# Six-bank ring for the first head's row-maximum units, and a regrouped projection order in the merge stage

A Trainium2 kernel in raw Bass, reviewed for correctness before it was run.

## The reference

~~~python
import jax, jax.numpy as jnp
from jax import lax
import numpy as np
D_MODEL = 1024
BATCH = 1
SEQ = 2048
DEPTH = 1
DEC_BATCH = 1
DEC_SEQ = 32
PAST_LEN = 2048
CHUNK = 64
CONV_DIM = D_MODEL // 2
CONV_W = 3
N_HEADS = 8
HEAD_DIM = 64
ATT_DIM = N_HEADS * HEAD_DIM
QBLOCK = 128
FORGET_BIAS = 2.0
LN_EPS = 1e-5
ALPHA = (2.0 * DEPTH) ** 0.25
BETA = (8.0 * DEPTH) ** -0.25
IN_COLS = 4 * CONV_DIM + 3 * ATT_DIM + N_HEADS + ATT_DIM + 2 * D_MODEL
kernel_name = "hybrid_shortconv_fox_stream_step"
def _split_points():
    sizes = [CONV_DIM] * 4 + [ATT_DIM] * 3 + [N_HEADS, ATT_DIM]
    pts, acc = [], 0
    for s in sizes:
        acc += s
        pts.append(acc)
    return pts
def _layer_norm(x, g, b):
    xf = x.astype(jnp.float32)
    mu = jnp.mean(xf, axis=-1, keepdims=True)
    var = jnp.mean(jnp.square(xf - mu), axis=-1, keepdims=True)
    y = (xf - mu) * lax.rsqrt(var + LN_EPS) * g.astype(jnp.float32) + b.astype(jnp.float32)
    return y.astype(x.dtype)
def _fox_attention(q, k, v, cq, ck, q_offset):
    b, tq, h, dh = q.shape
    tk = k.shape[1]
    qb = min(QBLOCK, tq)
    nb = tq // qb
    scale = dh ** -0.5
    q_blocks = q.reshape(b, nb, qb, h, dh).swapaxes(0, 1)
    cq_blocks = cq.reshape(b, nb, qb, h).swapaxes(0, 1)
    q_pos = (q_offset + jnp.arange(tq, dtype=jnp.int32)).reshape(nb, qb)
    k_pos = jnp.arange(tk, dtype=jnp.int32)
    ck_t = ck.swapaxes(1, 2)
    def one_block(args):
        qblk, cblk, pblk = args
        logits = jnp.einsum('bqhd,bkhd->bhqk', qblk, k, preferred_element_type=jnp.float32) * scale
        logits = logits + cblk.swapaxes(1, 2)[..., None] - ck_t[:, :, None, :]
        mask = k_pos[None, :] <= pblk[:, None]
        logits = jnp.where(mask, logits, -jnp.inf)
        probs = jax.nn.softmax(logits, axis=-1)
        return jnp.einsum('bhqk,bkhd->bqhd', probs.astype(v.dtype), v)
    out = lax.map(one_block, (q_blocks, cq_blocks, q_pos))
    return out.swapaxes(0, 1).reshape(b, tq, h, dh)
def _trunk_layer(x, w_in, b_f, conv_w, w_proj_a, w_proj_b, w_out, ln_g, ln_b,
                 conv_prev, past_k, past_v, past_logf):
    bsz, t, _ = x.shape
    proj = x @ w_in
    x_a, gate_b, gate_c, z_a, q, k, v, f_logit, z_b, merge = jnp.split(proj, _split_points(), axis=-1)
    u = gate_c * x_a
    if conv_prev is None:
        conv_prev = jnp.zeros((bsz, CONV_W - 1, CONV_DIM), u.dtype)
    full = jnp.concatenate([conv_prev.astype(u.dtype), u], axis=1)
    conv = sum(full[:, i:i + t] * conv_w[i] for i in range(CONV_W))
    y_a = gate_b * conv * jax.nn.silu(z_a)
    new_conv = full[:, -(CONV_W - 1):]
    q = q.reshape(bsz, t, N_HEADS, HEAD_DIM)
    k = k.reshape(bsz, t, N_HEADS, HEAD_DIM)
    v = v.reshape(bsz, t, N_HEADS, HEAD_DIM)
    logf = jax.nn.log_sigmoid(f_logit.astype(jnp.float32) + b_f.astype(jnp.float32))
    if past_k is None:
        c_new = jnp.cumsum(logf, axis=1)
        keys, vals, ck, offset = k, v, c_new, 0
    else:
        c_past = jnp.cumsum(past_logf.astype(jnp.float32), axis=1)
        c_new = c_past[:, -1:] + jnp.cumsum(logf, axis=1)
        keys = jnp.concatenate([past_k.astype(k.dtype), k], axis=1)
        vals = jnp.concatenate([past_v.astype(v.dtype), v], axis=1)
        ck = jnp.concatenate([c_past, c_new], axis=1)
        offset = past_k.shape[1]
    att = _fox_attention(q, keys, vals, c_new, ck, offset).reshape(bsz, t, ATT_DIM)
    y_b = att * jax.nn.silu(z_b)
    g = jax.nn.sigmoid(merge)
    g_a, g_b = g[..., :D_MODEL], g[..., D_MODEL:]
    mixed = g_a * (y_a @ w_proj_a) + g_b * (y_b @ w_proj_b)
    sub = mixed @ w_out
    y = _layer_norm(ALPHA * x + sub, ln_g, ln_b)
    return y, k, v, logf.astype(x.dtype), new_conv
def _run_trunk(x, ln_in_g, ln_in_b, w_in, b_f, conv_w, w_proj_a, w_proj_b, w_out, ln_g, ln_b,
               cache_k=None, cache_v=None, cache_logf=None, state_conv=None):
    h = _layer_norm(x, ln_in_g, ln_in_b)
    ks, vs, lfs, cs = [], [], [], []
    for l in range(DEPTH):
        has_past = cache_k is not None
        h, k, v, lf, cv = _trunk_layer(
            h, w_in[l], b_f[l], conv_w[l], w_proj_a[l], w_proj_b[l], w_out[l], ln_g[l], ln_b[l],
            state_conv[l] if has_past else None,
            cache_k[l] if has_past else None,
            cache_v[l] if has_past else None,
            cache_logf[l] if has_past else None)
        ks.append(k); vs.append(v); lfs.append(lf); cs.append(cv)
    return h, jnp.stack(ks), jnp.stack(vs), jnp.stack(lfs), jnp.stack(cs)
def setup_inputs(seed: int = 0) -> dict:
    key = jax.random.key(seed)
    ks = jax.random.split(key, 18)
    n = jax.random.normal
    f32 = jnp.float32
    return {
        "x_prompt": n(ks[0], (BATCH, SEQ, D_MODEL), f32),
        "x_sample": n(ks[1], (DEC_BATCH, DEC_SEQ, D_MODEL), f32),
        "cache_k": n(ks[2], (DEPTH, DEC_BATCH, PAST_LEN, N_HEADS, HEAD_DIM), f32),
        "cache_v": n(ks[3], (DEPTH, DEC_BATCH, PAST_LEN, N_HEADS, HEAD_DIM), f32),
        "cache_logf": jax.nn.log_sigmoid(FORGET_BIAS + n(ks[4], (DEPTH, DEC_BATCH, PAST_LEN, N_HEADS), f32)),
        "state_conv": n(ks[5], (DEPTH, DEC_BATCH, CONV_W - 1, CONV_DIM), f32),
        "ln_in_g": 1.0 + 0.02 * n(ks[6], (D_MODEL,), f32),
        "ln_in_b": 0.02 * n(ks[7], (D_MODEL,), f32),
        "w_in": n(ks[8], (DEPTH, D_MODEL, IN_COLS), f32) * D_MODEL ** -0.5,
        "b_f": FORGET_BIAS + 0.1 * n(ks[9], (DEPTH, N_HEADS), f32),
        "conv_w": n(ks[10], (DEPTH, CONV_W, CONV_DIM), f32) * CONV_W ** -0.5,
        "w_proj_a": n(ks[11], (DEPTH, CONV_DIM, D_MODEL), f32) * (CONV_DIM ** -0.5 * BETA),
        "w_proj_b": n(ks[12], (DEPTH, ATT_DIM, D_MODEL), f32) * (ATT_DIM ** -0.5 * BETA),
        "w_out": n(ks[13], (DEPTH, D_MODEL, D_MODEL), f32) * (D_MODEL ** -0.5 * BETA),
        "ln_g": 1.0 + 0.02 * n(ks[14], (DEPTH, D_MODEL), f32),
        "ln_b": 0.02 * n(ks[15], (DEPTH, D_MODEL), f32),
    }
def reference(x_prompt, x_sample, cache_k, cache_v, cache_logf, state_conv,
              ln_in_g, ln_in_b, w_in, b_f, conv_w, w_proj_a, w_proj_b, w_out, ln_g, ln_b):
    y_prompt, k_prompt, v_prompt, logf_prompt, conv_prompt = _run_trunk(
        x_prompt, ln_in_g, ln_in_b, w_in, b_f, conv_w, w_proj_a, w_proj_b, w_out, ln_g, ln_b)
    y_sample, k_sample, v_sample, logf_sample, conv_sample = _run_trunk(
        x_sample, ln_in_g, ln_in_b, w_in, b_f, conv_w, w_proj_a, w_proj_b, w_out, ln_g, ln_b,
        cache_k, cache_v, cache_logf, state_conv)
    return (y_prompt, y_sample, k_prompt, v_prompt, logf_prompt, conv_prompt,
            k_sample, v_sample, logf_sample, conv_sample)
_drawn_inputs = setup_inputs
def setup_inputs(seed=0):
    import zlib
    import numpy as np
    out = dict(_drawn_inputs(seed))
    spreads = {}
    factors = {'cache_k': 6.839,
     'cache_v': 5.028,
     'cache_logf': 8.0,
     'state_conv': 4.178,
     'ln_g': 2.875,
     'ln_b': 2.865}
    for name, (base, spread) in spreads.items():
        noise = np.random.default_rng([zlib.crc32(name.encode()), seed]).standard_normal(out[name].shape)
        drawn = base * np.exp(spread * noise) if base else spread * noise
        out[name] = __import__('jax').numpy.asarray(drawn.astype(out[name].dtype))
    for name, factor in factors.items():
        out[name] = (out[name] * factor).astype(out[name].dtype)
    return out
~~~

## The kernel before

This version passed the check below.

Parts that the change does not touch are left out, as marked.

~~~python
from contextlib import ExitStack
import concourse.bass as bass
from concourse import mybir
F32 = mybir.dt.float32
F32R = mybir.dt.float32r
BF16 = mybir.dt.bfloat16
ALU = mybir.AluOpType
ACT = mybir.ActivationFunctionType
AX_X = mybir.AxisListType.X
P = 128
D = 1024
KT = D // P
SEQ = 2048
DEC = 32
PAST = 2048
T = SEQ + DEC
CH = 416
NCH = T // CH
SUB = CH // 4
TAIL = SEQ - (NCH - 1) * CH
H = 8
HD = 64
ATT = H * HD
CONV = 512
CW = 3
NB = SEQ // P
QW = 512
NQ = SEQ // QW
EPS = 1e-5
ALPHA = 2.0 ** 0.25
SCALE = HD ** -0.5
MASKED = -1e30
CKW = SEQ + PAST + DEC
N_TILES = 48
def build(nc, x_prompt, x_sample, cache_k, cache_v, cache_logf, state_conv, ln_in, w_tiles, w_f, b_f,
# ... lines 36 to 43 left out
    def dram(name, shape):
        return nc.dram_tensor(name, shape, F32, kind="Internal").ap()
# ... lines 46 to 54 left out
    with ExitStack() as ctx:
        hT_hi = ctx.enter_context(nc.sbuf_tensor("hT_hi", [P, KT, T], F32R))
        hT_lo = ctx.enter_context(nc.sbuf_tensor("hT_lo", [P, KT, T], F32R))
        input_norm(nc, held, s, hT_hi, hT_lo, x_prompt, x_sample, ln_in, ident)
        first_w = (ctx.enter_context(nc.sbuf_tensor("w0", [P, KT, P], F32)),
                   *(ctx.enter_context(nc.sbuf_tensor(n, [P, KT, P], F32R)) for n in ("w0_hi", "w0_lo")))
# ... lines 61 to 69 left out
def tools(nc, ctx, held, tag):
    def sb(name, shape, dt=F32):
        return ctx.enter_context(nc.sbuf_tensor(f"{tag}_{name}", shape, dt))
    def pb(name, shape=(P, 512), dt=F32):
        return ctx.enter_context(nc.psum_tensor(f"{tag}_{name}", list(shape), dt))
    def sem(name):
        held.append(nc.alloc_semaphore(name=f"{tag}_{name}"))
# ... lines 77 to 84 left out
def input_norm(nc, held, s, hT_hi, hT_lo, x_prompt, x_sample, ln_in, ident):
    with ExitStack() as ctx:
# ... lines 87 to 107 left out
        N = NB + 1
# ... lines 109 to 255 left out
def forget_gates(nc, held, s, hT_hi, hT_lo, first_w, first_tile, w_f, b_f, cache_logf, ident, logf_prompt, logf_sample):
    with ExitStack() as ctx:
# ... lines 258 to 287 left out
        def _(sp):
# ... lines 289 to 294 left out
            for i, (_, _, cols) in enumerate(parts):
                sp.wait_ge(lo_done, (1, 1 + NCH)[i])
                for a, b, at in cols:
                    sp.dma_start(ck[0, :, at:at + b - a], hi[:, a:b].bitcast(F32)).then_inc(out_ck, 16)
                    sp.dma_start(ck[1, :, at:at + b - a], lo[:, a:b].bitcast(F32)).then_inc(out_ck, 16)
                    n += 32
                sp.wait_ge(out_ck, n)
# ... lines 302 to 316 left out
        def _(dve):
            dve.wait_ge(loaded, 64)
            dve.wait_ge(zeroed, 3)
            dve.tensor_copy(wf_hi[:, :, 0:H], wf[:, :, :]).then_inc(w_hi, 1)
            dve.wait_ge(w_hi, 1)
            dve.tensor_tensor(wf_lo[:, :, 0:H], wf[:, :, :], wf_hi[:, :, 0:H].bitcast(F32), ALU.subtract)\
               .then_inc(w_lo, 1)
            for q in range(4):
                dve.wait_ge(past_turned, q + 1)
# ... lines 326 to 365 left out
        def _(act):
            act.wait_ge(tile_in, 16)
            act.activation(first_w[1][:, :, :], first_w[0][:, :, :], ACT.Copy).then_inc(tile_hi, 1)
            def sums_high(n):
                tok = slice(n * CH, (n + 1) * CH)
                act.wait_ge(summed, n + 1)
                if n == 0:
                    act.wait_ge(out_ck, 32)
                act.activation(hi[:, tok], cum[:, tok], ACT.Copy, scale=-8.0).then_inc(hi_done, 1)
            for n in range(NCH):
                tok = slice(n * CH, (n + 1) * CH)
                act.wait_ge(proj_done, n + 1)
                act.activation(logf[:, tok], proj[n][0:H, 0:CH], ACT.Identity, bias=bias[:, :]).then_inc(z_done, 1)
                act.wait_ge(z_done, n + 1)
                act.activation(cum[:, tok], logf[:, tok], ACT.Abs).then_inc(soft, 1)
                act.wait_ge(soft, 2 * n + 1)
                act.activation(cum[:, tok], cum[:, tok], ACT.Exp, scale=-1.0).then_inc(soft, 1)
                if n == 2:
                    act.wait_ge(past_summed, 1)
                    act.activation(hi[:, 0:PAST], cum_past[:, :], ACT.Copy, scale=-8.0).then_inc(past_hi, 1)
            act.wait_ge(soft, 2 * NCH)
            for n in range(NCH + 2):
                if n < NCH:
                    tok = slice(n * CH, (n + 1) * CH)
                    act.activation(cum[:, tok], cum[:, tok], ACT.Ln, bias=1.0).then_inc(logged, 1)
                if n >= 2:
                    sums_high(n - 2)
        @block.tensor
        def _(pe):
            pe.wait_ge(loaded, 64)
            pe.wait_ge(w_lo, 1)
            for n in range(NCH):
                tok = slice(n * CH, (n + 1) * CH)
                project(pe, proj[n][:, 0:CH], [(wf_hi[:, k, :], wf_lo[:, k, :], hT_hi[:, k, tok], hT_lo[:, k, tok])
                                               for k in range(KT)]).then_inc(proj_done, 1)
                if n == 0:
                    for q in range(4):
# ... lines 403 to 411 left out
            last.then_inc(rows_turned, 1)
def project(pe, out, parts):
    for i, (w_hi, w_lo, x_hi, x_lo) in enumerate(parts):
        pe.matmul(out, w_hi, x_hi, start=(i == 0), stop=False)
# ... lines 416 to 418 left out
def projections(nc, held, s, hT_hi, hT_lo, first_w, w_tiles, conv_w, state_conv, ident,
                k_prompt, v_prompt, k_sample, v_sample, conv_prompt, conv_sample):
    with ExitStack() as ctx:
# ... lines 422 to 427 left out
        GAP = SEQ + CW - 1
        U = sb("u", [P, T + 2 * (CW - 1)])
# ... lines 430 to 457 left out
        def _(sp):
# ... lines 459 to 466 left out
            def next_w(t, b):
                wait(w_lo_done, t + 1)
                sp.dma_start(w[b][:, :, :], w_tiles[bass.ds(t + 2, 1)].rearrange("a p k n -> (a p) k n"))\
                  .then_inc(w_in[b], 16)
# ... lines 471 to 552 left out
        def _(pe):
            def chunk(t, b, n):
                if n == 0:
                    pe.wait_ge(w_lo_done, t + 1)
                pe.wait_ge(bank_free[n], t + 1)
                project(pe, bank[n][:, 0:CH], [(w_hi[b][:, k, :], w_lo[b][:, k, :], hT_hi[:, k, toks(n)],
                                                hT_lo[:, k, toks(n)]) for k in range(KT)]).then_inc(proj_done, 1)
            def turn(j, b, n):
                if b == 0:
# ... lines 562 to 589 left out
        def _(pool):
            def low_w(t, b):
                pool.wait_ge(w_hi_done, t + 1)
                pool.tensor_tensor(w_lo[b][:, :, :], w[b][:, :, :], w_hi[b][:, :, :].bitcast(F32), ALU.subtract).then_inc(w_lo_done, 1)
            pool.sem_inc(w_lo_done, 1)
            low_w(1, 1)
# ... lines 596 to 599 left out
        def _(act):
            def high_w(t, b):
                act.wait_ge(w_in[b], 8 * t + 16 - 8 * b)
                act.wait_ge(proj_done, 5 * t - 5)
                act.activation(w_hi[b][:, :, :], w[b][:, :, :], ACT.Copy).then_inc(w_hi_done, 1)
            def through(t, n, a, func):
                act.wait_ge(proj_done, 5 * t + n + 1)
                act.wait_ge(a_out[n % 2], left(a, n))
                to = out_a[:, n % 2, 0:CH]
# ... lines 609 to 611 left out
            def keep_full(t, c, n, done):
                act.wait_ge(proj_done, 5 * t + n + 1)
                act.wait_ge(turned, 5 * c + n + 1 if n == 0 else 5 * c + n)
                return act.activation(full_t[:, n % 2, :], bank[n][:, 0:CH], ACT.Copy).then_inc(done, 1)
            def rows_c(c, n):
                act.wait_ge(turned, 5 * c + n + 2)
# ... lines 618 to 627 left out
            act.wait_ge(w_in[1], 16)
            act.activation(w_hi[1][:, :, :], w[1][:, :, :], ACT.Copy).then_inc(w_hi_done, 1)
            with act.Fori(0, 4) as j:
                for n in range(NCH):
                    act.wait_ge(proj_done, 20 * j + n + 1)
                    act.wait_ge(gated, 5 * j + n + 1)
                    act.activation(xa[:, toks(n)], bank[n][:, 0:CH], ACT.Copy).then_inc(bank_free[n], 1)
                high_w(4 * j + 2, 0)
                high_w(4 * j + 3, 1)
                for n in range(NCH):
                    act.wait_ge(proj_done, 20 * j + 10 + n + 1)
                    act.activation(xa[:, toks(n)], bank[n][:, 0:CH], ACT.Silu).then_inc(bank_free[n], 1)
                high_w(4 * j + 4, 0)
                for n in range(NCH):
                    if n < 2:
                        act.wait_ge(bank_free[0], 4 * j + 3)
                    else:
                        act.wait_ge(b_done, 5 * j + n - 1)
                    act.wait_ge(gated, 5 * j + n + 6)
                    act.wait_ge(a_out[n % 2], left(j, n))
                    act.activation(out_a[:, n % 2, 0:CH], full_t[:, n % 2, :], ACT.Copy).then_inc(a_done, 1)
# ... lines 649 to 698 left out
        def _(dve):
            dve.memset(U[:, 0:CW - 1], 0.0).then_inc(edges, 1)
            dve.wait_ge(edges, 1)
            dve.wait_ge(const_in, 32)
            def low(n, a, b, src, rows, width):
                dve.wait_ge(a_done, 5 * a + n + 1)
                dve.wait_ge(b_out[n % 2], left(b, n))
                return dve.tensor_tensor(out_b[0:rows, n % 2, 0:width], src,
                                         out_a[0:rows, n % 2, 0:width].bitcast(F32), ALU.subtract)
            with dve.Fori(0, 4) as j:
# ... lines 709 to 711 left out
                for n in range(NCH):
                    dve.wait_ge(proj_done, 5 * t + n + 1)
                    for to, col in spans(n, CW - 1):
                        last = dve.tensor_tensor(U[:, to], bank[n][:, col], xa[:, toks(n)][:, col], ALU.mult)
# ... lines 716 to 718 left out
                dve.wait_ge(state_in, 16 * j + 16)
                dve.wait_ge(gated, 5 * j + 5)
                L = T + CW - 1
                tap = cw[:, bass.ds(j, 1), :].rearrange("p j w -> p (j w)")
# ... lines 723 to 728 left out
                for n in range(NCH + 1):
                    if n < NCH:
                        dve.wait_ge(proj_done, 5 * (t + 2) + n + 1)
                        if n >= 2:
                            dve.wait_ge(b_done, 5 * j + n - 1)
# ... lines 734 to 737 left out
                        dve.tensor_tensor(full_t[:, n % 2, :], full_t[:, n % 2, :], xa[:, toks(n)], ALU.mult)\
                           .then_inc(gated, 1)
                    if n:
                        low(n - 1, j, j, full_t[:, (n - 1) % 2, :], P, CH).then_inc(b_done, 1)
            with dve.Fori(0, 4) as j:
                for n in range(NCH):
                    low(n, 4 + 2 * j, 4 + 2 * j, bank[n][:, 0:CH], P, CH).then_inc(bank_free[n], 1)
                for n in range(NCH):
                    low(n, 5 + 2 * j, 5 + 2 * j, turn_bank[0:SUB, :], SUB, 4 * P).then_inc(b_done, 1)
            with dve.Fori(0, 4) as j:
                for n in range(NCH):
                    low(n, 12 + j, 12 + j, bank[n][:, 0:CH], P, CH).then_inc(bank_free[n], 1)
def prompt_attention(nc, held, s, ident, causal):
    with ExitStack() as ctx:
        sb, pb, sem = tools(nc, ctx, held, "at")
        HR = HD + 4
# ... lines 754 to 762 left out
        RING = 4
        p = sb("p", [P, RING, QW])
        p_hi = sb("p_hi", [P, RING, QW], F32R)
        p_lo = sb("p_lo", [P, RING, QW], F32R)
        eye = sb("eye", [P, P])
        mask = sb("mask", [P, P])
        eye_b = sb("eye_b", [P, P], BF16)
        mask_b = sb("mask_b", [P, P], BF16)
        piece_max = sb("piece_max", [P, NB, NQ])
        row_max = sb("row_max", [P, NB])
        neg_max = sb("neg_max", [P, 2 * NB], F32R)
        neg_rows = sb("neg_rows", [2 * NB, P])
        y = sb("y", [HD + 1, 2, SEQ])
        sums = sb("sums", [P, NB])
        rcp = sb("rcp", [P, NB])
        rcp_all = sb("rcp_all", [HD, SEQ])
        y_hi = sb("y_hi", [HD, 2, QW], F32R)
        y_lo = sb("y_lo", [HD, 2, QW], F32R)
        s_bank = [pb(f"s{i}") for i in range(RING)]
        o_bank = [pb(f"o{i}") for i in range(2)]
        m_bank = [pb(f"m{i}") for i in range(2)]
        const_in, ones_set, q2_set, consts = sem("const_in"), sem("ones_set"), sem("q2_set"), sem("consts")
        main_in = [sem(f"main_in{i}") for i in range(2)]
        max_in = [sem(f"max_in{i}") for i in range(2)]
        m_in = [sem(f"m_in{i}") for i in range(2)]
        s_done = sem("s_done")
        p_done = sem("p_done")
        lo_dve, lo_pool = sem("lo_dve"), sem("lo_pool")
        pv_done = sem("pv_done")
        unit_done = sem("unit_done")
        unit_read = sem("unit_read")
        maxed, split, turned, rows_done = sem("maxed"), sem("split"), sem("turned"), sem("rows_done")
        o_read = sem("o_read")
        sum_out, sums_in, rcp_done, rcp_out, rcp_in = (
            sem("sum_out"), sem("sums_in"), sem("rcp_done"), sem("rcp_out"), sem("rcp_in"))
        zb_in = [sem(f"zb_in{i}") for i in range(2)]
        y_scaled = sem("y_scaled")
        y_gated, yh_done, yl_done = sem("y_gated"), sem("yh_done"), sem("yl_done")
        y_out = [sem(f"y_out{i}") for i in range(2)]
        sp_passed = sem("sp_passed")
        steps = [(q, kb) for q in range(NQ) for kb in range(4 * q + 4)]
        NS = len(steps)
        ends = [steps.index((q, 4 * q + 3)) for q in range(NQ)]
        units = [(i, c) for i in range(NB) for c in range(i // 4 + 1)]
        NU = len(units)
        LEAD = 3
        POOLS = 4
        def step_units(st):
            return range(min(NU, st * 4 // 3), min(NU, (st + 1) * 4 // 3))
        INVERT = 9
        FINISH = {20 + 4 * q + x + x // 2: (q, x) for x in range(3) for q in range(NQ)}
        FINISH_LOW = {st + 5: q for st, (q, x) in FINISH.items() if x == 0}
        TURN = 31
# ... lines 816 to 927 left out
        def _(pe):
            def scores(h, b, st):
# ... lines 930 to 936 left out
                pe.wait_ge(p_done, NS * h + st + 1)
                bank = s_bank[st % RING]
                diagonal = kb >= 4 * q
                pe.matmul(bank[:, cols], ks[:, b, keys], qs[:, b, asked], start=True, stop=False)
                last = pe.matmul(bank[:, cols], k2[:, b, keys], q2[:, b, asked], start=False, stop=not diagonal)
                if diagonal:
                    last = pe.matmul(bank[:, d * P:(d + 1) * P], eye_b[:, :], mask_b[:, :], start=False, stop=True)
                last.then_inc(s_done, 1)
            def values(h, b, st):
                q, kb = steps[st]
                d = max(0, kb - 4 * q)
                cols = slice(d * P, QW)
                if kb == 0:
                    pe.wait_ge(o_read, NQ * h + q + 1)
                pe.wait_ge(*low_value(h, st))
                r = st % RING
                o = o_bank[q % 2][:, cols]
                pe.matmul(o, v_hi[:, b, kb, :], p_hi[:, r, cols], start=(kb == 0), stop=False)
                pe.matmul(o, v_hi[:, b, kb, :], p_lo[:, r, cols], start=False, stop=False)
                pe.matmul(o, v_lo[:, b, kb, :], p_hi[:, r, cols], start=False, stop=(kb == 4 * q + 3))\
                  .then_inc(pv_done, 1)
            def unit(h, b, u):
                i, c = units[u]
                end = min((c + 1) * QW, (i + 1) * P)
                width = end - c * QW
                if u == 0:
                    pe.wait_ge(max_in[b], used(h, b, 48))
                    if not isinstance(h, int) or h:
                        pe.wait_ge(rows_done, h)
                pe.wait_ge(unit_read, NU * h + u + 1)
                bank = m_bank[u % 2]
                last = pe.matmul(bank[:, 0:width], qm[0:HD + 2, b, i * P:(i + 1) * P], km[0:HD + 2, b, c * QW:end],
                                 start=True, stop=(c < i // 4))
                if c == i // 4:
                    last = pe.matmul(bank[:, width - P:width], mask_b[:, :], eye_b[:, :], start=False, stop=True)
                last.then_inc(unit_done, 1)
            def turn(h):
                pe.wait_ge(split, h + 1)
                pe.transpose(m_bank[0][0:2 * NB, 0:P], neg_max[:, :].bitcast(F32), eye[:, :]).then_inc(turned, 1)
            def head(h, b, more=True, ahead=True):
                for st in range(NS):
                    if st + LEAD < NS:
                        scores(h, b, st + LEAD)
                    elif ahead:
                        scores(h + 1, 1 - b, st + LEAD - NS)
                    if more:
                        for u in step_units(st):
                            unit(h + 1, 1 - b, u)
                        if st == TURN:
                            turn(h + 1)
                    values(h, b, st)
            pe.wait_ge(consts, 2)
            pe.wait_ge(ones_set, 5)
            for u in range(NU):
                unit(0, 0, u)
            turn(0)
            for st in range(LEAD):
                scores(0, 0, st)
            with pe.Fori(0, H // 2 - 1) as i:
                head(2 * i, 0)
                head(2 * i + 1, 1)
            head(H - 2, 0)
            head(H - 1, 1, False, False)
        @block.scalar
        def _(act):
            act.sem_inc(p_done, RING)
            act.sem_inc(pv_done, RING)
            act.sem_inc(unit_read, 2)
            act.sem_inc(o_read, 2)
            def probs(h, st):
                q, kb = steps[st]
                cols = slice(max(0, kb - 4 * q) * P, QW)
                r = st % RING
                act.wait_ge(s_done, NS * h + st + 1)
                act.wait_ge(pv_done, NS * h + st + 1)
                act.activation(p[:, r, cols], s_bank[r][:, cols], ACT.Exp, scale=SCALE)
                act.activation(p_hi[:, r, cols], s_bank[r][:, cols], ACT.Exp, scale=SCALE).then_inc(p_done, 1)
            def copy_rows(h, b):
                act.wait_ge(turned, h + 1)
                if not isinstance(h, int) or h:
                    act.wait_ge(m_in[1 - b], used(h - 1, 1 - b, 32))
                act.activation(neg_rows[:, :], m_bank[0][0:2 * NB, 0:P], ACT.Copy).then_inc(rows_done, 1)
            def head(h, b, more=True):
                for st in range(NS):
# ... lines 1021 to 1038 left out
                upper(H - 1, 1, q)
        @block.vector
        def _(dve):
            for t in (qm, k2):
                dve.memset(t[HD:HR, :, :].bitcast(F32), 1.0).then_inc(ones_set, 1)
            dve.wait_ge(const_in, 32)
            dve.tensor_copy(eye_b[:, :], eye[:, :]).then_inc(consts, 1)
            dve.tensor_copy(mask_b[:, :], mask[:, :]).then_inc(consts, 1)
            scale, gate, lower = finishing(dve)
            def low(h, st):
                if st % POOLS == POOLS - 1:
                    return
                q, kb = steps[st]
                cols = slice(max(0, kb - 4 * q) * P, QW)
                r = st % RING
                dve.wait_ge(p_done, NS * h + st + 1 + RING)
                dve.tensor_tensor(p_lo[:, r, cols], p[:, r, cols], p_hi[:, r, cols].bitcast(F32), ALU.subtract)\
                   .then_inc(lo_dve, 1)
            def unit(h, u):
                i, c = units[u]
                width = min((c + 1) * QW, (i + 1) * P) - c * QW
                dve.wait_ge(unit_done, NU * h + u + 1)
                dve.tensor_reduce(piece_max[:, i, c:c + 1], m_bank[u % 2][:, 0:width], AX_X, ALU.max)\
                   .then_inc(unit_read, 1)
            def whole_max(h):
                dve.wait_ge(unit_read, NU * h + NU + 2)
                if not isinstance(h, int) or h:
                    dve.wait_ge(turned, h)
                dve.tensor_reduce(row_max[:, :], piece_max[:, :, :], AX_X, ALU.max).then_inc(maxed, 1)
                dve.wait_ge(maxed, 2 * h + 1)
                dve.tensor_scalar(neg_max[:, 0:NB], row_max[:, :], -1.0, None, ALU.mult).then_inc(maxed, 1)
                dve.wait_ge(maxed, 2 * h + 2)
                dve.scalar_tensor_tensor(out=neg_max[:, NB:2 * NB], in0=row_max[:, :], scalar=-1.0,
                                         in1=neg_max[:, 0:NB].bitcast(F32), op0=ALU.mult, op1=ALU.subtract)\
                   .then_inc(split, 1)
            def take(h, b, q):
                dve.wait_ge(pv_done, NS * h + ends[q] + 1 + RING)
                if not isinstance(h, int) or h > 1:
                    dve.wait_ge(yl_done, NQ * (h - 1))
                dve.tensor_copy(y[:, b, q * QW:(q + 1) * QW], o_bank[q % 2][0:HD + 1, :]).then_inc(o_read, 1)
            def invert(h):
                dve.wait_ge(sums_in, 16 * h + 16)
                if not isinstance(h, int) or h:
                    dve.wait_ge(rcp_out, 16 * h)
                dve.reciprocal(rcp[:, :], sums[:, :]).then_inc(rcp_done, 1)
            def head(h, b, more=True):
                for st in range(NS):
                    if st + 1 < NS:
                        low(h, st + 1)
                    elif more or not b:
                        low(h + 1, 0)
                    if more:
                        for u in step_units(st):
                            unit(h + 1, u)
                            if u == NU - 1:
                                whole_max(h + 1)
                    if st - 2 in ends[:-1]:
                        take(h, b, ends.index(st - 2))
                    if b and st == 1:
                        take(h - 1, 1 - b, NQ - 1)
                    if st == INVERT and (not isinstance(h, int) or h):
                        invert(h - 1)
                if b:
                    take(h, b, NQ - 1)
            dve.wait_ge(ones_set, 5)
            for u in range(NU):
                unit(0, u)
            whole_max(0)
            low(0, 0)
            head(0, 0)
            head(1, 1)
            with dve.Fori(1, H // 2 - 1) as i:
                head(2 * i, 0)
                head(2 * i + 1, 1)
            head(H - 2, 0)
            head(H - 1, 1, False)
            invert(H - 1)
            for q in range(NQ):
                scale(H - 1, 1, q)
                gate(H - 1, 1, q)
            for q in range(NQ):
                lower(H - 1, 1, q)
        @block.gpsimd
        def _(pool):
            pool.memset(q2[HD:HR, :, :].bitcast(F32), 1.0).then_inc(q2_set, 1)
            pool.wait_ge(q2_set, 1)
            pool.memset(v_hi[:, :, :, HD:P].bitcast(F32), 1.0).then_inc(ones_set, 1)
            pool.memset(v_lo[:, :, :, HD:P].bitcast(F32), 0.0).then_inc(ones_set, 1)
            pool.memset(piece_max[:, :, :], -3e38).then_inc(ones_set, 1)
            def low(h, st):
                q, kb = steps[st]
# ... lines 1130 to 1149 left out
def sample_attention(nc, held, s, cache_k, cache_v, ident, causal, blocks):
    with ExitStack() as ctx:
        sb, pb, sem = tools(nc, ctx, held, "sa")
        NK = NB + 1
        KEYS = PAST + DEC
        PAIRS = H // 2
        HQ = H * DEC
        PIECE = 4 * P
        NP = PAST // PIECE
        GF = ATT // 2
        WIDE = HQ + 2 * DEC
# ... lines 1161 to 1203 left out
        NEW = slice(PAST, KEYS)
        NT = NB // 2 + 1
# ... lines 1206 to 1300 left out
        def _(dve):
# ... lines 1302 to 1327 left out
            dve.wait_ge(piece_maxed, 2 * NP + 2)
            dve.tensor_reduce(row_max[:, :], piece_max[:, :, :], AX_X, ALU.max).then_inc(maxed, 1)
            dve.wait_ge(maxed, 1)
            dve.tensor_scalar(shift[:, :], row_max[:, :], -SCALE, None, ALU.mult).then_inc(shifted, 1)
            for n in range(NT):
                lower(n)
                if n >= NT - 3 and n < NT - 1:
                    g = n - (NT - 3)
                    dve.wait_ge(exped, 2 * NP + 2)
                    dve.tensor_reduce(sums[:, g:g + 1], probs[:, g, :], AX_X, ALU.add).then_inc(summed, 1)
            dve.wait_ge(summed, 2)
            dve.reciprocal(rcp[:, :], sums[:, :]).then_inc(rcp_done, 1)
# ... lines 1340 to 1356 left out
        def _(pe):
# ... lines 1358 to 1424 left out
            for g in range(2):
                for a in range(2):
                    at = (2 * g + a) * P
                    last = pe.transpose(s_bank[0][:, at:at + P], y_rows[:, g, a * P:(a + 1) * P], eye[:, :])
            last.then_inc(y_turned, 1)
def merge(nc, held, s, wpa_tiles, wpb_tiles):
    with ExitStack() as ctx:
        sb, pb, sem = tools(nc, ctx, held, "mg")
        YT = CONV // P
        names = ("yah", "yal", "ybh", "ybl")
        ys = {n: sb(n, [P, YT, T], F32R) for n in names}
        w = sb("w", [P, 2, 2 * YT, P])
        w_hi = sb("w_hi", [P, 4, 2 * YT, P], F32R)
        w_lo = sb("w_lo", [P, 4, 2 * YT, P], F32R)
        gates = sb("gates", [P, 4, 2, CH])
        part = sb("part", [P, 2, 2, CH])
        mixed = sb("mixed", [P, 2, CH])
        banks = [[pb(f"b{i}{x}") for x in "ab"] for i in range(4)]
        y_in = [sem(f"y_in{n}") for n in range(NCH)]
        w_in = [sem(f"w_in{i}") for i in range(2)]
        g_in = [sem(f"g_in{i}") for i in range(4)]
        m_out = [sem(f"m_out{i}") for i in range(2)]
        w_hi_done, w_lo_done, proj_done = sem("w_hi"), sem("w_lo"), sem("proj")
        gated = sem("gated")
        added = sem("added")
        NT = D // P // 4
        IT = 4 * NCH
        items = [(n, b) for n in range(NCH) for b in range(4)]
        block = ctx.enter_context(nc.Block())
        @block.sync
        def _(sp):
            for q in m_out:
                sp.sem_inc(q, 16)
            def load_w(t, b):
                for x, tiles in enumerate((wpa_tiles, wpb_tiles)):
                    sp.dma_start(w[:, b % 2, x * YT:(x + 1) * YT], tiles[4 * t + b]).then_inc(w_in[b % 2], 16)
            def load_y(n):
                tok = slice(n * CH, (n + 1) * CH)
                for name in names:
                    sp.dma_start(ys[name][:, :, tok].bitcast(F32), s[name][:, tok].rearrange("(k p) t -> p k t", p=P))\
                      .then_inc(y_in[n], 16)
            def load_gates(t, n, b):
                own = slice((4 * t + b) * P, (4 * t + b + 1) * P)
                sp.dma_start(gates[:, b], s["g"].rearrange("(x r) t -> r x t", x=2)[own, :, n * CH:(n + 1) * CH])\
                  .then_inc(g_in[b], 16)
            load_w(0, 0)
            load_w(0, 1)
            load_y(0)
            for b in range(4):
                load_gates(0, 0, b)
            for b in range(2, 4):
                sp.wait_ge(w_lo_done, b - 1)
                load_w(0, b)
            load_y(1)
            load_y(2)
            for t in range(NT):
                for n, b in items:
                    c = IT * t + 4 * n + b
                    sp.wait_ge(gated, c + 5)
                    if n < NCH - 1:
                        load_gates(t, n + 1, b)
# ... lines 1486 to 1492 left out
                    if t + 1 < NT and (n, b // 2) in ((1, 0), (NCH - 1, 1)):
                        sp.wait_ge(w_lo_done, 4 * (t + 1) + b - 1)
                        load_w(t + 1, b)
            for q in m_out:
                sp.wait_ge(q, 16 + 16 * NT * IT // 2)
        @block.scalar
        def _(act):
            act.sem_inc(gated, 4)
            act.sem_inc(added, 2)
            for t in range(NT):
                for b in range(4):
                    act.wait_ge(w_in[b % 2], 32 * (2 * t + b // 2) + 32)
                    if t:
                        act.wait_ge(proj_done, IT * t - 3 + b)
                    act.activation(w_hi[:, b], w[:, b % 2], ACT.Copy).then_inc(w_hi_done, 1)
        @block.gpsimd
        def _(pool):
            def low_w(t, b):
                pool.wait_ge(w_hi_done, 4 * t + b + 1)
                pool.tensor_tensor(w_lo[:, b], w[:, b % 2], w_hi[:, b].bitcast(F32), ALU.subtract)\
                    .then_inc(w_lo_done, 1)
            for b in range(4):
                low_w(0, b)
            for t in range(NT):
                for n, b in items:
                    c = IT * t + 4 * n + b
                    pool.wait_ge(gated, c + 5)
                    pool.wait_ge(m_out[b % 2], 16 * (c // 2) + 16)
                    pool.tensor_tensor(mixed[:, b % 2], part[:, b % 2, 0], part[:, b % 2, 1], ALU.add)\
                        .then_inc(added, 1)
                    if n == NCH - 1 and t + 1 < NT:
                        low_w(t + 1, b)
        @block.vector
        def _(dve):
            with dve.Fori(0, NT) as t:
                for n, b in items:
                    c = IT * t + 4 * n + b
                    dve.wait_ge(proj_done, c + 1)
                    dve.wait_ge(g_in[b], 16 * (NCH * t + n) + 16)
                    dve.wait_ge(added, c + 1)
                    for x in range(2):
                        last = dve.tensor_tensor(part[:, b % 2, x], banks[b][x][:, 0:CH], gates[:, b, x], ALU.mult)
                    last.then_inc(gated, 1)
        @block.tensor
        def _(pe):
            with pe.Fori(0, NT) as t:
                for n, b in items:
                    c = IT * t + 4 * n + b
                    tok = slice(n * CH, (n + 1) * CH)
                    if n == 0:
                        pe.wait_ge(w_lo_done, 4 * t + b + 1)
                    pe.wait_ge(y_in[n], 64)
                    pe.wait_ge(gated, c + 1)
                    for x, (hi, lo) in enumerate((("yah", "yal"), ("ybh", "ybl"))):
                        last = project(pe, banks[b][x][:, 0:CH],
                                       [(w_hi[:, b, x * YT + k, :], w_lo[:, b, x * YT + k, :],
                                         ys[hi][:, k, tok], ys[lo][:, k, tok]) for k in range(YT)])
                    last.then_inc(proj_done, 1)
def output_norm(nc, held, s, w_out, ln_out, y_prompt, y_sample):
    with ExitStack() as ctx:
        sb, pb, sem = tools(nc, ctx, held, "ln1")
        w = sb("w", [P, KT, D])
        w_hi = sb("w_hi", [P, KT, D], F32R)
        w_lo = sb("w_lo", [P, KT, D], F32R)
        m = [sb(f"m{i}", [P, KT, P]) for i in range(2)]
        m_hi = [sb(f"m_hi{i}", [P, KT, P], F32R) for i in range(4)]
        m_lo = [sb(f"m_lo{i}", [P, KT, P], F32R) for i in range(4)]
        h = sb("h", [P, 2, D])
        y = sb("y", [P, 2, D])
        gain = sb("gain", [P, D])
        shift = sb("shift", [P, D])
        stats = sb("stats", [P, 2, 12])
        mv = sb("mv", [P, 2, 2])
        var = sb("var", [P, 2])
        rstd = sb("rstd", [P, 2])
        nmr = sb("nmr", [P, 2])
        power = sb("power", [P, 1])
        first_banks = [pb(f"f{i}", (P, D)) for i in range(2)]
        banks = [pb(f"b{i}", (P, D)) for i in range(2)]
        const_in, w_in, aux = sem("const_in"), [sem(f"w_in{k}") for k in range(KT)], sem("aux")
# ... lines 1573 to 1580 left out
        N = NB + 1
# ... lines 1582 to 1624 left out
        def _(pe):
            def tile(t, b):
# ... lines 1627 to 1629 left out
                for half in range(2):
                    for k in range(KT):
                        last = piece(banks[b], 2 + b, half, k)
                last.then_inc(proj_done, 1)
            def piece(bank, slot, half, k):
                cols = slice(half * 512, (half + 1) * 512)
                to = bank[:, cols]
# ... lines 1637 to 1640 left out
            for k in range(KT):
                pe.wait_ge(w_lo_done, k + 1)
                for b in range(2):
                    for half in range(2):
                        last = piece(first_banks[b], b, half, k)
                    if k == KT - 1:
                        last.then_inc(proj_done, 1)
            tile(2, 0)
            tile(3, 1)
# ... lines 1650 to 1654 left out
        def _(act):
            def high(t, b, rows, first=False):
                act.wait_ge(m_in[b], 8 * t + 16 - 8 * b)
                if not isinstance(t, int) or t >= 4:
                    act.wait_ge(proj_done, t - 1)
                act.activation(m_hi[b if first else 2 + b][:, :, 0:rows], m[b][:, :, 0:rows], ACT.Copy).then_inc(m_hi_done, 1)
            def norm(t, b, rows):
# ... lines 1662 to 1666 left out
            for k in range(KT):
                act.wait_ge(w_in[k], 16)
                act.activation(w_hi[:, k], w[:, k], ACT.Copy).then_inc(w_hi_done, 1)
            high(2, 0, P)
            high(3, 1, P)
# ... lines 1672 to 1683 left out
        def _(dve):
# ... lines 1685 to 1689 left out
            def stat(t, b, rows, first=False):
                r = slice(0, rows)
                dve.wait_ge(proj_done, t + 1)
                dve.wait_ge(h_in[b], 8 * t + 16 - 8 * b)
                if not first:
# ... lines 1695 to 1714 left out
            for k in range(KT):
                dve.wait_ge(w_hi_done, k + 1)
                dve.tensor_tensor(w_lo[:, k], w[:, k], w_hi[:, k].bitcast(F32), ALU.subtract).then_inc(w_lo_done, 1)
            low(2, 0, P)
            low(3, 1, P)
# ... lines 1720 to 1750 left out
def kernel(**inputs):
# ... lines 1752 to 1763 left out
    feed = dict(
# ... lines 1765 to 1772 left out
        blocks=np.tile(np.repeat(np.eye(H, dtype=np.float32), DEC, axis=1), (2, 1)),
# ... lines 1774 to 1780 left out
    args = {n: nc.dram_tensor(n, x.shape, mybir.dt.from_np(x.dtype), kind="ExternalInput").ap()
            for n, x in feed.items()}
    args |= {n: nc.dram_tensor(n, x, F32, kind="ExternalOutput").ap() for n, x in shapes.items()}
# ... lines 1784 to 1792 left out
~~~

## The change

The row-maximum pass of head 0 runs before any score exists, so the four score banks are idle. The change lends them to that pass: `first_banks = m_bank + s_bank` lets TensorE run six units ahead of VectorE's reductions instead of two. In the merge stage, each token chunk now does its four A projections before its four B projections, and each half has its own load semaphores. TensorE can then start once the A activations have arrived.

~~~diff
--- before.py
+++ after.py
@@ -780,8 +780,9 @@
         y_lo = sb("y_lo", [HD, 2, QW], F32R)
         s_bank = [pb(f"s{i}") for i in range(RING)]
         o_bank = [pb(f"o{i}") for i in range(2)]
         m_bank = [pb(f"m{i}") for i in range(2)]
+        first_banks = m_bank + s_bank
         const_in, ones_set, q2_set, consts = sem("const_in"), sem("ones_set"), sem("q2_set"), sem("consts")
         main_in = [sem(f"main_in{i}") for i in range(2)]
         max_in = [sem(f"max_in{i}") for i in range(2)]
         m_in = [sem(f"m_in{i}") for i in range(2)]
@@ -954,18 +955,18 @@
                 pe.matmul(o, v_hi[:, b, kb, :], p_hi[:, r, cols], start=(kb == 0), stop=False)
                 pe.matmul(o, v_hi[:, b, kb, :], p_lo[:, r, cols], start=False, stop=False)
                 pe.matmul(o, v_lo[:, b, kb, :], p_hi[:, r, cols], start=False, stop=(kb == 4 * q + 3))\
                   .then_inc(pv_done, 1)
-            def unit(h, b, u):
+            def unit(h, b, u, bank, ring=2):
                 i, c = units[u]
                 end = min((c + 1) * QW, (i + 1) * P)
                 width = end - c * QW
                 if u == 0:
                     pe.wait_ge(max_in[b], used(h, b, 48))
                     if not isinstance(h, int) or h:
                         pe.wait_ge(rows_done, h)
-                pe.wait_ge(unit_read, NU * h + u + 1)
-                bank = m_bank[u % 2]
+                if not isinstance(h, int) or h or u >= ring:
+                    pe.wait_ge(unit_read, NU * h + u + 3 - ring)
                 last = pe.matmul(bank[:, 0:width], qm[0:HD + 2, b, i * P:(i + 1) * P], km[0:HD + 2, b, c * QW:end],
                                  start=True, stop=(c < i // 4))
                 if c == i // 4:
                     last = pe.matmul(bank[:, width - P:width], mask_b[:, :], eye_b[:, :], start=False, stop=True)
@@ -980,16 +981,16 @@
                     elif ahead:
                         scores(h + 1, 1 - b, st + LEAD - NS)
                     if more:
                         for u in step_units(st):
-                            unit(h + 1, 1 - b, u)
+                            unit(h + 1, 1 - b, u, m_bank[u % 2])
                         if st == TURN:
                             turn(h + 1)
                     values(h, b, st)
             pe.wait_ge(consts, 2)
             pe.wait_ge(ones_set, 5)
             for u in range(NU):
-                unit(0, 0, u)
+                unit(0, 0, u, first_banks[u % 6], 6)
             turn(0)
             for st in range(LEAD):
                 scores(0, 0, st)
             with pe.Fori(0, H // 2 - 1) as i:
@@ -1053,13 +1054,13 @@
                 r = st % RING
                 dve.wait_ge(p_done, NS * h + st + 1 + RING)
                 dve.tensor_tensor(p_lo[:, r, cols], p[:, r, cols], p_hi[:, r, cols].bitcast(F32), ALU.subtract)\
                    .then_inc(lo_dve, 1)
-            def unit(h, u):
+            def unit(h, u, bank):
                 i, c = units[u]
                 width = min((c + 1) * QW, (i + 1) * P) - c * QW
                 dve.wait_ge(unit_done, NU * h + u + 1)
-                dve.tensor_reduce(piece_max[:, i, c:c + 1], m_bank[u % 2][:, 0:width], AX_X, ALU.max)\
+                dve.tensor_reduce(piece_max[:, i, c:c + 1], bank[:, 0:width], AX_X, ALU.max)\
                    .then_inc(unit_read, 1)
             def whole_max(h):
                 dve.wait_ge(unit_read, NU * h + NU + 2)
                 if not isinstance(h, int) or h:
@@ -1088,9 +1089,9 @@
                     elif more or not b:
                         low(h + 1, 0)
                     if more:
                         for u in step_units(st):
-                            unit(h + 1, u)
+                            unit(h + 1, u, m_bank[u % 2])
                             if u == NU - 1:
                                 whole_max(h + 1)
                     if st - 2 in ends[:-1]:
                         take(h, b, ends.index(st - 2))
@@ -1101,9 +1102,9 @@
                 if b:
                     take(h, b, NQ - 1)
             dve.wait_ge(ones_set, 5)
             for u in range(NU):
-                unit(0, u)
+                unit(0, u, first_banks[u % 6])
             whole_max(0)
             low(0, 0)
             head(0, 0)
             head(1, 1)
@@ -1439,9 +1440,9 @@
         gates = sb("gates", [P, 4, 2, CH])
         part = sb("part", [P, 2, 2, CH])
         mixed = sb("mixed", [P, 2, CH])
         banks = [[pb(f"b{i}{x}") for x in "ab"] for i in range(4)]
-        y_in = [sem(f"y_in{n}") for n in range(NCH)]
+        y_in = [[sem(f"y{x}_in{n}") for x in "ab"] for n in range(NCH)]
         w_in = [sem(f"w_in{i}") for i in range(2)]
         g_in = [sem(f"g_in{i}") for i in range(4)]
         m_out = [sem(f"m_out{i}") for i in range(2)]
         w_hi_done, w_lo_done, proj_done = sem("w_hi"), sem("w_lo"), sem("proj")
@@ -1459,11 +1460,11 @@
                 for x, tiles in enumerate((wpa_tiles, wpb_tiles)):
                     sp.dma_start(w[:, b % 2, x * YT:(x + 1) * YT], tiles[4 * t + b]).then_inc(w_in[b % 2], 16)
             def load_y(n):
                 tok = slice(n * CH, (n + 1) * CH)
-                for name in names:
+                for x, name in enumerate(names):
                     sp.dma_start(ys[name][:, :, tok].bitcast(F32), s[name][:, tok].rearrange("(k p) t -> p k t", p=P))\
-                      .then_inc(y_in[n], 16)
+                      .then_inc(y_in[n][x // 2], 16)
             def load_gates(t, n, b):
                 own = slice((4 * t + b) * P, (4 * t + b + 1) * P)
                 sp.dma_start(gates[:, b], s["g"].rearrange("(x r) t -> r x t", x=2)[own, :, n * CH:(n + 1) * CH])\
                   .then_inc(g_in[b], 16)
@@ -1535,20 +1536,22 @@
                     last.then_inc(gated, 1)
         @block.tensor
         def _(pe):
             with pe.Fori(0, NT) as t:
-                for n, b in items:
-                    c = IT * t + 4 * n + b
+                for n in range(NCH):
                     tok = slice(n * CH, (n + 1) * CH)
-                    if n == 0:
-                        pe.wait_ge(w_lo_done, 4 * t + b + 1)
-                    pe.wait_ge(y_in[n], 64)
-                    pe.wait_ge(gated, c + 1)
                     for x, (hi, lo) in enumerate((("yah", "yal"), ("ybh", "ybl"))):
-                        last = project(pe, banks[b][x][:, 0:CH],
-                                       [(w_hi[:, b, x * YT + k, :], w_lo[:, b, x * YT + k, :],
-                                         ys[hi][:, k, tok], ys[lo][:, k, tok]) for k in range(YT)])
-                    last.then_inc(proj_done, 1)
+                        pe.wait_ge(y_in[n][x], 32)
+                        for b in range(4):
+                            if x == 0:
+                                if n == 0:
+                                    pe.wait_ge(w_lo_done, 4 * t + b + 1)
+                                pe.wait_ge(gated, IT * t + 4 * n + b + 1)
+                            last = project(pe, banks[b][x][:, 0:CH],
+                                           [(w_hi[:, b, x * YT + k, :], w_lo[:, b, x * YT + k, :],
+                                             ys[hi][:, k, tok], ys[lo][:, k, tok]) for k in range(YT)])
+                            if x == 1:
+                                last.then_inc(proj_done, 1)
 def output_norm(nc, held, s, w_out, ln_out, y_prompt, y_sample):
     with ExitStack() as ctx:
         sb, pb, sem = tools(nc, ctx, held, "ln1")
         w = sb("w", [P, KT, D])
~~~

## The check

The check is the build for the chip, then a run in the instruction-level simulator with its race detector on. The run must end, and the outputs must be finite and agree with the reference within bounds. The ways it can end:

A. it passes
B. a data race: two accesses to the same memory (SBUF, PSUM or DRAM) that nothing orders, a PSUM bank conflict among them
C. a semaphore race: a wait that different increments can meet, or an increment or clear that is not ordered with a wait and can change what the wait sees
D. deadlock or hang: instructions wait on each other for ever, whether the build finds the cycle, the simulator stops, or the run times out
E. NaN or inf turns up in an output or on the way
F. wrong values: finite, but they differ from the reference by more than the check allows
G. a read of memory that was never written or still holds another tile's data, or an access out of bounds
H. the build refuses the kernel: no space, an operand or instruction that the hardware rules do not allow, or a check of the builder such as low-precision accumulation
I. the chip stops the program with an error

## The review, before the run

**Head 0 units, bank reuse.** TensorE writes `first_banks[u % 6]` and VectorE reads the same index. Unit u reuses the bank of unit u-6, so u-5 reads must be done. With the primer of 2, that is a `unit_read` of u-3, which `u + 3 - ring` gives for ring 6. For ring 2 it gives the old u+1. The data ordering is sound: reaching 3 needs at least one VectorE increment, because ScalarE contributes only 2.

**Handover of `s_bank` to the scores.** `scores(0, 0, st)` waits on `p_done`, which is primed and says nothing about VectorE's reads. It follows `turn(0)`, however, which waits `split >= 1`. `split` follows `whole_max(0)`, which waits `unit_read >= NU + 2` = 42, so all 40 reads are done. Safe. The first score matmul has `start=True`, so old written-bits do not matter.

**Later heads.** `unit(h + 1, ...)` uses `m_bank[u % 2]` on both engines. At h = 1, u = 0 the wait is 41 and 42 has already been reached. `rows_done` still protects `m_bank[0]`. Safe.

**Who increments `unit_read`.** There are two producers: ScalarE with `act.sem_inc(unit_read, 2)`, and VectorE with one increment per reduction.

- Before the change, unit 0 waited `unit_read >= 1`. Only the primer could meet that wait, because VectorE's first reduction needs `unit_done` from that same unit. The primer was therefore ordered before every VectorE increment.
- Now `if not isinstance(h, int) or h or u >= ring` skips the wait for units 0 to 5. TensorE starts after `consts`, `ones_set` and `max_in`, which come from VectorE, GpSimd and DMA. No visible line orders ScalarE's primer before them.
- VectorE can thus add 1 for each of units 0 to 5 while the primer is still pending. The first wait, at u = 6, asks for 3. Primer plus read 0 meets it, and so do reads 0, 1 and 2 without the primer. These are two different sets of increments, unordered with each other.
- The later head-0 waits have the same ambiguity until some wait forces the primer. A late primer would only make TensorE wait longer, so no value is wrong. A detector that requires each wait to have one determined set of increments will still object.
- `ones_set` also has two unordered producers, but its waits ask for the full 5, so nothing is ambiguous there. The visible primers `pv_done`, `o_read`, `gated` and `added` are each waited on, directly or through a chain, before the second producer can increment.

This is the place that deserves the least trust. Only the SP code left out could supply an order, if head 0's loads waited on ScalarE. Nothing suggests that they do.

**Merge, loads.** `names` has four entries and `x // 2` sends two DMAs to each semaphore. That makes 32, matching `wait_ge(y_in[n][x], 32)`. Each is loaded once and stays true in both trips.

**Merge, banks.** `banks[b][0]` is written after `gated >= c + 1`, meaning item c-4 has been consumed. `banks[b][1]` is written later on the same engine. `proj_done` still increments in item order, after the B half, so `c + 1` covers both banks. The first `gated` wait still forces ScalarE's primer of 4 before any VectorE increment.

**Merge, weights and liveness.** `w_hi[:, b]` is rewritten after `proj_done >= IT * t - 3 + b`, which covers both halves of the last item. `w_lo` follows `gated`. TensorE now needs all four `w_lo` of trip t before it finishes item 0. Those depend only on trip t-1 items (for t = 0, only on loads), so there is no cycle.

**Build, numerics and memory.** Five more semaphores and no new tensors are added. PSUM stays within eight banks in each phase. The per-bank accumulation order is unchanged, and every read has a prior write.

Chances: A 0.34, B 0.05, C 0.54, D 0.02, E 0.01, F 0.01, G 0.01, H 0.02, I 0.00.

Forecast: C.

## The result

The version failed with a semaphore race.

~~~text
SemaphoreRace: DVE (I-7419) increments semaphore 116:at_unit_read from 4 to 5 and is not ordered after PE (I-4079)'s wait for it >= 3, which can be met by Activation (I-6138) (incremented it to 2) and also by this update: on hardware the wait may pass after either.
~~~

## The repair

A later version passed the same check. Against the failing version:

~~~diff
--- before.py
+++ after.py
@@ -982,18 +982,19 @@
                         scores(h + 1, 1 - b, st + LEAD - NS)
                     if more:
                         for u in step_units(st):
                             unit(h + 1, 1 - b, u, m_bank[u % 2])
                         if st == TURN:
                             turn(h + 1)
                     values(h, b, st)
             pe.wait_ge(consts, 2)
             pe.wait_ge(ones_set, 5)
+            pe.wait_ge(unit_read, 2)
             for u in range(NU):
                 unit(0, 0, u, first_banks[u % 6], 6)
             turn(0)
             for st in range(LEAD):
                 scores(0, 0, st)
             with pe.Fori(0, H // 2 - 1) as i:
                 head(2 * i, 0)
                 head(2 * i + 1, 1)
             head(H - 2, 0)
~~~

## Why

**The fault.** `unit_read` has two producers. ScalarE primes it with `act.sem_inc(unit_read, 2)`. VectorE adds one per reduction with `.then_inc(unit_read, 1)`. A wait on such a count is ambiguous where the reductions could meet it without the primer and nothing orders the primer first.

Before the change, every unit on TensorE waited, and unit 0 of head 0 waited for `unit_read >= 1`. VectorE's first reduction waits for `unit_done`, which that same unit raises. So only ScalarE's primer could meet the first wait, and this ordered the primer before all of VectorE's increments.

The change put the wait under `if not isinstance(h, int) or h or u >= ring:`. With `ring` 6 and h = 0, units 0 to 5 run with no wait on `unit_read`. TensorE's remaining waits before them, on `consts`, `ones_set` and `max_in[b]`, show no link to ScalarE. The primer lost its order.

**The arithmetic of the message.** The first remaining wait is unit 6's: `NU * h + u + 3 - ring` = 0 + 6 + 3 - 6 = 3. No other TensorE wait on this semaphore asks for 3, since head 0's later ones ask for 4 and more and those of head 1 start at 40 + 0 + 3 - 2 = 41.

In the simulated order ScalarE came first and took the count from 0 to 2. The reductions of units 0, 1 and 2 then took it to 3, 4 and 5. The update "from 4 to 5" is therefore the reduction of unit 2.

- With the primer counted, the wait for 3 is met by the primer and reduction 0.
- Without it, reductions 0, 1 and 2 also make 3, so the third is the first that could meet the wait alone.

Besides VectorE's start-up waits and its own earlier reductions, reduction 2 needs only `unit_done` from unit 2. TensorE issues that unit before its wait, so nothing orders the reduction after the wait. This is what the tool states: the wait can be met with the help of Activation "and also by this update".

The same count repeats at unit 7 and later: the wait asks for u - 3, and u - 3 reductions can exist without the primer. The message names the first.

**The repair.** It adds one line, `pe.wait_ge(unit_read, 2)`, before the loop over head 0's units. At that point no unit has been issued, so no reduction can have incremented the count. Only the primer can bring it to 2, so the primer precedes every `unit_done` and through it every VectorE increment. Unit 6's wait for 3 then means the primer plus reduction 0, and later waits follow in VectorE's own order.

This cures the ordering and does not silence the check: the order that the old first wait gave is put back. The six-bank ring and its wait formula stay as they were. The shortened waits were already right for the data, since a count of u - 3 contains at least u - 5 reductions however it is made up.

**What has nothing to do with it.** The merge hunks, with `y_in` split per half and the projections regrouped, are unchanged in the version that passed. So are `first_banks` and the bank arguments of `unit`.

**Not settled.** Whether a wait for 1 in place of 2 would also serve is not run, though the primer is a single increment of 2. The gain in time is not shown.

## On a chip

By the code alone this would do no harm to the data: any count that lets unit u through holds at least u - 5 reductions, so the bank is already read, and a late primer only makes TensorE wait longer. ScalarE's primer depends on nothing shown, so it should arrive and no hang follows; none of this was run on a chip, and of hardware the tool says only that "on hardware the wait may pass after either".

## The review in hindsight

The review forecast C and named the mechanism that the tool reported. The deciding step was to ask who may increment `unit_read`, and not only whether the count protects the bank: "Only the primer could meet that wait" for the old code, then "Now `if not isinstance(h, int) or h or u >= ring` skips the wait for units 0 to 5."

It worked the numbers to the same pair of sets: "Primer plus read 0 meets it, and so do reads 0, 1 and 2 without the primer." Read 2 is the update from 4 to 5 in the message. It also kept the two questions apart, finding the bank reuse sound and the semaphore ambiguous.

The review named one thing that could have spared the version, the load code that is left out, which might have ordered the primer; it did not say what the 0.34 left on A rested on. The result shows that nothing there did. There is no real flaw to name.

## What to carry to other kernels

A wait that the primer already satisfies may still do work: it can be the only thing that orders the primer before the other producer's increments. When a change drops or delays the first waits on a semaphore that one engine primes and another increments, count whether the first remaining wait can be met by the second engine alone. If it can, one cure is a wait for the primer's value before the consumer's first issue, as in the passing version; check that the second engine alone cannot reach that value before that issue, or this wait is ambiguous too.
